# A change to a kernel

A Trainium2 kernel in raw Bass. Each change is traced through the code before it is run; then its result is given, and at the end why.

## The inputs

From the reference program:

~~~python
D_MODEL = 1024
BATCH = 1
SEQ = 1024
DEPTH = 1
DEC_BATCH = 1
DEC_SEQ = 64
PAST_LEN = 2048
CHUNK = 64
Q_BLOCK = 128
MIX_WIDTH = D_MODEL
DIFF_WIDTH = MIX_WIDTH // 2
SB_WIDTH = MIX_WIDTH - DIFF_WIDTH
DIFF_HEADS = 4
DIFF_QK_DIM = 64
DIFF_V_DIM = DIFF_WIDTH // DIFF_HEADS
DIFF_QK_WIDTH = DIFF_HEADS * 2 * DIFF_QK_DIM
SB_HEADS = 8
SB_HEAD_DIM = SB_WIDTH // SB_HEADS
IN_WIDTH = 2 * DIFF_QK_WIDTH + DIFF_WIDTH + 3 * SB_WIDTH
D_FF = -(-8 * D_MODEL // (3 * 256)) * 256
RMS_EPS = 1e-6
NEG_INF = -1e30
kernel_name = 'hymba_diff_stickbreak_stream_step'
_drawn_inputs = setup_inputs
def setup_inputs(seed: int = 0) -> dict:
    key = jax.random.key(seed)
    ks = jax.random.split(key, 20)
    f32 = jnp.float32
    nrm = lambda k, shape, scale: jax.random.normal(k, shape, f32) * scale
    return {
        'x_prompt': nrm(ks[0], (BATCH, SEQ, D_MODEL), 1.0),
        'x_sample': nrm(ks[1], (DEC_BATCH, DEC_SEQ, D_MODEL), 1.0),
        'cache_diff_k': nrm(ks[2], (DEPTH, DEC_BATCH, PAST_LEN, DIFF_HEADS, 2 * DIFF_QK_DIM), 1.0),
        'cache_diff_v': nrm(ks[3], (DEPTH, DEC_BATCH, PAST_LEN, DIFF_HEADS, DIFF_V_DIM), 1.0),
        'cache_sb_k': nrm(ks[4], (DEPTH, DEC_BATCH, PAST_LEN, SB_HEADS, SB_HEAD_DIM), 1.0),
        'cache_sb_v': nrm(ks[5], (DEPTH, DEC_BATCH, PAST_LEN, SB_HEADS, SB_HEAD_DIM), 1.0),
        'norm_attn_g': 1.0 + nrm(ks[6], (DEPTH, D_MODEL), 0.02),
        'w_in': nrm(ks[7], (DEPTH, D_MODEL, IN_WIDTH), D_MODEL ** -0.5),
        'lambda_q1': nrm(ks[8], (DEPTH, DIFF_QK_DIM), 0.1),
        'lambda_k1': nrm(ks[9], (DEPTH, DIFF_QK_DIM), 0.1),
        'lambda_q2': nrm(ks[10], (DEPTH, DIFF_QK_DIM), 0.1),
        'lambda_k2': nrm(ks[11], (DEPTH, DIFF_QK_DIM), 0.1),
        'diff_subln_g': 1.0 + nrm(ks[12], (DEPTH, DIFF_V_DIM), 0.02),
        'w_out': nrm(ks[13], (DEPTH, MIX_WIDTH, D_MODEL), MIX_WIDTH ** -0.5),
        'norm_ffn_g': 1.0 + nrm(ks[14], (DEPTH, D_MODEL), 0.02),
        'w_gate': nrm(ks[15], (DEPTH, D_MODEL, D_FF), D_MODEL ** -0.5),
        'w_up': nrm(ks[16], (DEPTH, D_MODEL, D_FF), D_MODEL ** -0.5),
        'w_down': nrm(ks[17], (DEPTH, D_FF, D_MODEL), D_FF ** -0.5),
        'norm_final_g': 1.0 + nrm(ks[18], (D_MODEL,), 0.02),
    }
def setup_inputs(seed=0):
    import zlib
    import numpy as np
    out = dict(_drawn_inputs(seed))
    spreads = {}
    factors = {'norm_attn_g': 2.734,
     'lambda_k1': 8.0,
     'lambda_q2': 8.0,
     'diff_subln_g': 6.046,
     'norm_ffn_g': 4.566,
     'norm_final_g': 8.402,
     'cache_diff_k': 8.0,
     'cache_diff_v': 8.0}
    for name, (base, spread) in spreads.items():
        noise = np.random.default_rng([zlib.crc32(name.encode()), seed]).standard_normal(out[name].shape)
        drawn = base * np.exp(spread * noise) if base else spread * noise
        out[name] = __import__('jax').numpy.asarray(drawn.astype(out[name].dtype))
    for name, factor in factors.items():
        out[name] = (out[name] * factor).astype(out[name].dtype)
    return out
~~~

## The kernel

This version passes the check below. Parts that the changes do not touch are left out, as marked.

~~~python
import itertools
import math
from contextlib import ExitStack
import concourse.bass as bass
from concourse import mybir
F32 = mybir.dt.float32
F32R = mybir.dt.float32r
ALU = mybir.AluOpType
ACT = mybir.ActivationFunctionType
AX = mybir.AxisListType
P = 128
CHUNK = 64
# ... lines 13 to 29 left out
def project(nc, t):
    tiles = token_tiles(t["seq"], t["dec"])
    dec = t["dec"]
    NT, T = len(tiles), t["seq"] + dec
    D = t["x_prompt"].shape[1]
# ... lines 35 to 37 left out
    with ExitStack() as ctx:
# ... lines 39 to 46 left out
        squares = sbuf("squares", [P, D])
        g_sb = sbuf("g_sb", [P, D])
# ... lines 49 to 51 left out
        nT_hi = sbuf("nT_hi", [P, KD, T + dec], F32R)
        nT_lo = sbuf("nT_lo", [P, KD, T], F32R)
# ... lines 54 to 56 left out
        out_sb = t["staging"][:, 0:4 * BANK].rearrange("p (s n) -> p s n", n=BANK)
# ... lines 58 to 70 left out
        w_lo_done = sem("w_lo_done")
# ... lines 72 to 77 left out
        early = g_sb[:, 0:6 * CHUNK].rearrange("p (j n) -> p j n", n=CHUNK)
# ... lines 79 to 83 left out
        def _(sp):
            def load_w(g):
                if g >= 2:
                    sp.wait_ge(w_lo_done, lo_parts(g - 2, KD))
                    sp.wait_ge(w_lo_first, KD // 2)
                sp.dma_start(w_raw[:, g % 2], w_in[:, :, g * BANK:(g + 1) * BANK]).then_inc(w_loaded[g % 2], 16)
            for i in range(NT):
# ... lines 91 to 95 left out
                if i == 0:
                    sp.dma_start(g_sb[:], t["norm_attn_g"].partition_broadcast(P)).then_inc(g_loaded, 16)
# ... lines 98 to 109 left out
            for slot, kind in zip(t["raw_order"], "qk"):
                sp.dma_start(t["staging"][:, slot * BANK:(slot + 1) * BANK].rearrange("p (i n) -> p i n", n=P),
# ... lines 112 to 114 left out
        def _(pool):
            def split_w(g):
                for k in range(0, KD, 1 if g else 2):
# ... lines 118 to 120 left out
                    nc.gpsimd.tensor_tensor(w_lo[g % 2][:, k], w_raw[:, g % 2, k],
                                            w_hi[g % 2][:, k].bitcast(F32), ALU.subtract).then_inc(w_lo_done, 1)
# ... lines 123 to 132 left out
        def _(act):
            def square(i):
                n = tiles[i][1]
                act.wait_ge(x_loaded[i % 3], 16 * (i // 3 + 1))
                norm_rows_act(nc, act, x_sb[0:n, i % 3], squares[0:n], sumsq[0:n, i:i + 1], squared, i)
# ... lines 138 to 170 left out
        def _(dve):
# ... lines 172 to 177 left out
            def norm(i):
# ... lines 179 to 184 left out
                nc.vector.scalar_tensor_tensor(xn[0:n, i % 2], x_sb[0:n, i % 3], rstd[0:n, i:i + 1], g_sb[0:n],
                                               ALU.mult, ALU.mult).then_inc(normed, 1)
            def split_n(i):
                t0, n = tiles[i]
                for j in range(2):
                    q = 2 * i + j
                    dve.wait_ge(n_hi, q + 1)
                    dst = nT_hi[:, 4 * j:4 * j + 4, T:T + n] if i == NT - 1 else nT_lo[:, 4 * j:4 * j + 4, t0:t0 + n]
# ... lines 193 to 225 left out
        def _(pe):
# ... lines 227 to 238 left out
            def multiply_sample(g):
                m = g * NT + NT - 1
                wide, narrow = ps_proj[:, m % 4], ps_proj[0:dec, m % 4]
                for k in range(KD):
                    both = nT_hi[:, k, T - dec:T + dec]
# ... lines 244 to 252 left out
            for g in range(NG):
                for i in range(NT):
# ... lines 255 to 267 left out
                    for k in range(KD):
                        if i == 0 and g == 0 and k % 2:
                            pe.wait_ge(w_lo_first, k // 2 + 1)
                        elif i == 0:
                            pe.wait_ge(w_lo_done, lo_parts(g, k + 1))
# ... lines 273 to 290 left out
def attend(nc, t):
    seq, dec, past = t["seq"], t["dec"], t["past"]
    NU, ND, SPU = 8, 4, 5
    NSTEP, SB0 = NU * SPU, ND * SPU
# ... lines 295 to 325 left out
    def blocks(x):
# ... lines 327 to 331 left out
    def groups(x):
        sizes = (4, 4, 3, 3, 3) if is_sample(x) else (3, 3, 3) if is_diff(x) else (4, 4, 4, 4, 2)
        ends = list(itertools.accumulate(sizes))
        return [blocks(x)[b - a:b] for a, b in zip(sizes, ends)]
# ... lines 336 to 350 left out
    for u in range(NU):
# ... lines 352 to 400 left out
    with ExitStack() as ctx:
# ... lines 402 to 420 left out
        raw = t["staging"][:].rearrange("p (s i n) -> p s i n", s=RAW, n=P)
# ... lines 422 to 472 left out
        def _(sp):
# ... lines 474 to 562 left out
            for i in iterations:
# ... lines 564 to 566 left out
                if i % SPU == 1 and 0 <= (i + 4) // SPU < NU:
# ... lines 568 to 570 left out
                if i == NSTEP - 1:
                    sp.wait_ge(wo_lo_done, 2 * KD)
                    sp.wait_ge(prep_turned, PREPS * NU)
                    sp.wait_ge(shifted, VPIECES * (NU - ND))
# ... lines 575 to 709 left out
        def _(dve):
# ... lines 711 to 828 left out
            def split_w_out(n):
                k, j = divmod(n, 2)
                e = raw_of["wout", n]
                if n == 0:
                    dve.wait_ge(scored, seg0[SPU * (NU - 1)])
# ... lines 834 to 1010 left out
def mix(nc, t):
    tiles = token_tiles(t["seq"], t["dec"])
    NT = len(tiles)
    D = t["x_prompt"].shape[1]
# ... lines 1015 to 1017 left out
    HK = KD // 2
    wo_hi, wo_lo = t["wo_hi"], t["wo_lo"]
    lam = t["lam"]
    with ExitStack() as ctx:
# ... lines 1022 to 1036 left out
        g_sb = sbuf("g3", [P, D])
# ... lines 1038 to 1070 left out
        def _(sp):
# ... lines 1072 to 1079 left out
            sp.dma_start(g_sb[:], t["norm_ffn_g"].partition_broadcast(P)).then_inc(g_loaded, 16)
# ... lines 1081 to 1149 left out
        def _(dve):
            def combine(i):
# ... lines 1152 to 1154 left out
                squares = squares_m[0:n]
# ... lines 1156 to 1161 left out
                nc.vector.tensor_tensor(squares, d, d, ALU.mult).then_inc(combined, 1)
                dve.wait_ge(combined, 5 * i + 1)
                nc.vector.tensor_reduce(head_sq[0:n, i], squares.rearrange("p (h v) -> p h v", h=NH),
# ... lines 1165 to 1195 left out
            def norm(i):
                n = tiles[i][1]
                dve.wait_ge(rstd_done, 2 * (i + 1))
                nc.vector.scalar_tensor_tensor(xn[0:n], h_ring[0:n, i % 3], rstd[0:n, i:i + 1], g_sb[0:n],
# ... lines 1200 to 1255 left out
                for j in range(2):
                    m = 2 * i + j
                    if m >= 4:
                        pe.wait_ge(h_added, m - 3)
                    for k in range(KD):
                        out = ps_h[0:n, m % 4]
                        if i == NT - 1:
                            wide, both = ps_h[:, m % 4], mT_hi[:, i % 2, k]
                            b_hi, b_lo = (x[:, k, j * BANK:(j + 1) * BANK] for x in (wo_hi, wo_lo))
                            if k == 0:
                                nc.tensor.matmul(wide, both, b_hi, start=True, stop=False)
                                nc.tensor.matmul(out, both[:, 0:n], b_lo, start=False, stop=False)
                            else:
                                nc.tensor.matmul(out, both[:, 0:n], b_lo, start=False, stop=False)
                                last = nc.tensor.matmul(wide, both, b_hi, start=False, stop=(k == KD - 1))
                            continue
                        b_hi, b_lo = (x[:, k, j * BANK:(j + 1) * BANK] for x in (wo_hi, wo_lo))
                        nc.tensor.matmul(out, mT_hi[:, i % 2, k, 0:n], b_hi, start=(k == 0), stop=False)
                        nc.tensor.matmul(out, mT_hi[:, i % 2, k, 0:n], b_lo, start=False, stop=False)
                        last = nc.tensor.matmul(out, mT_lo[:, i % 2, k, 0:n], b_hi, start=False, stop=(k == KD - 1))
                    last.then_inc(multiplied, 1)
                    if j == 0 and i == 0:
                        turn_m(1)
                    if j == 0 and i >= 1:
                        turn_n(i - 1)
            turn_n(NT - 1)
def load_pair(t, sp, u, dst):
    w = t["w_up" if u % 2 else "w_gate"].rearrange("(k p) n -> p k n", p=P)
    c = u // 2 * 2 * P
    sp.dma_start(dst, w[:, :, c:c + 2 * P]).then_inc(t["pair_loaded"][u % 2], 16)
def feed(nc, t):
    seq, dec = t["seq"], t["dec"]
    tiles = token_tiles(seq, dec)
    NT, T = len(tiles), seq + dec
    D = t["x_prompt"].shape[1]
    KD = D // P
    HK = KD // 2
    TH = t["half"]
    near = seq - TH
    CW = TH // 2
    WIDTH = HK * TH
    NF = t["w_gate"].shape[1] // P
    NU = NF
    NPROD = 7
    M = NPROD * NU
    RING = 6
    G = NF // 2
    NY = 2 * NT
    AREAS = 7
    with ExitStack() as ctx:
        def sbuf(name, shape, dtype=F32):
            return ctx.enter_context(nc.sbuf_tensor(name, shape, dtype))
        def psum(name, shape):
            return ctx.enter_context(nc.psum_tensor(name, shape, F32))
        def sem(name):
            return ctx.enter_context(nc.semaphore(name))
        staging, shared, blocks, raw_n, spare = t["staging"], t["shared"], t["blocks"], t["raw_n"], t["spare"]
        part_late = sbuf("part_late", [P, 2 * WIDTH], F32R)
        areas = t["areas"] + [part_late[:]]
        part_hi, part_lo = ([x[:, s * WIDTH:(s + 1) * WIDTH].rearrange("p (k n) -> p k n", k=HK) for x in areas]
                            for s in range(2))
        IN_SHARED = (shared.shape[1] - 6 * WIDTH) // (2 * HK * P)
        ring_more = sbuf("ring_more", [P, (RING - IN_SHARED) * 2 * HK * P], F32R)
        def ring_slot(s):
            x, s = (shared[:, 6 * WIDTH:], s) if s < IN_SHARED else (ring_more, s - IN_SHARED)
            return [x[:, (2 * s + a) * HK * P:(2 * s + a + 1) * HK * P].rearrange("p (k n) -> p k n", k=HK)
                    for a in range(2)]
        ring = [ring_slot(s) for s in range(RING)]
        aux = sbuf("aux", [P, TH + HK * P])
        first = aux[:, 0:TH]
        s4 = aux[:, TH:].rearrange("p (k n) -> p k n", n=P)
        s1, s2 = (staging[:, 2 * D + a * HK * P:2 * D + (a + 1) * HK * P].rearrange("p (k n) -> p k n", k=HK)
                  for a in range(2))
        pair_raw = t["pair_raw"]
        gate = blocks[:, 3 * WIDTH:3 * WIDTH + 4 * TH].rearrange("p (b n) -> p b n", n=TH)
        hidden = blocks[:, 4 * WIDTH:4 * WIDTH + 4 * TH].rearrange("p (b n) -> p b n", n=TH)
        ps = psum("ps_up", [P, 4, 2, BANK])
        ps_y = ps[:].rearrange("p a b n -> p (a b) n")
        def bank(u, s):
            return ps[:, (NPROD * u + s) % 4, :, 0:CW]
# ... lines 1336 to 1350 stand in the diff
            return x[:, hi:hi + T + dec], x[:, lo:lo + T - dec], x[:, w_hi:w_hi + D], x[:, w_lo:w_lo + D]
        sumsq = sbuf("sumsq4", [P, NT])
        ms = sbuf("ms4", [P, NT])
        rstd = sbuf("rstd4", [P, NT])
        n_hi, n_lo, sums = t["n_hi"], t["n_lo"], t["sums"]
        pair_loaded = t["pair_loaded"]
        w_sums = sem("w_sums")
        w_hi_done = sem("w_hi_done4")
        w_lo_done = sem("w_lo_done4")
        multiplied = sem("multiplied4")
        first_done = sem("first_done")
        gate_done = sem("gate_done")
        c11_done = sem("c11_done")
        p165_done = sem("p165_done")
        p16_done = sem("p16_done")
        p167_done = sem("p167_done")
        c22_done = sem("c22_done")
        c21_done = sem("c21_done")
        c12_done = sem("c12_done")
        hidden_done = sem("hidden_done")
        hidden_stored = sem("hidden_stored")
        hT_loaded = [sem(f"hT_loaded{i}") for i in range(2)]
        wd_loaded = [sem(f"wd_loaded{i}") for i in range(2)]
        f_hi = sem("f_hi")
        h_lo = sem("h_lo")
        h_lo_s = sem("h_lo_s")
        wd_lo_done = sem("wd_lo_done")
        h_loaded = [sem(f"h_back{i}") for i in range(NT)]
        g_loaded = sem("g_loaded4")
        y_done = sem("y_done")
        y_added = sem("y_added")
        lows_added = sem("lows_added4")
        squared = sem("squared4")
        rstd_done = sem("rstd_done4")
        y_normed = sem("y_normed")
        y_stored = sem("y_stored")
        block = ctx.enter_context(nc.Block())
        def raw_parts(u):
            x = pair_raw[u % 2]
            return x[:, 0:HK, 0:P], x[:, HK:, 0:P], x[:, 0:HK, P:], x[:, HK:, P:]
        def product_source(m):
            u, s = divmod(m, NPROD)
            a11, a12, a21, a22 = raw_parts(u)
            return ((a11, 0), (a12, 0), (s2, 2), (s1, 1), (a21, 3), (a22, 0), (s4, 4))[s]
        def done(u, s):
            return NPROD * u + s + 1
        @block.sync
        def _(sp):
            def load(u):
                if u == 1:
                    sp.wait_ge(n_lo, 3)
                    sp.wait_ge(sums, 6)
                elif u >= 2:
                    sp.wait_ge(w_lo_done, NPROD * (u - 2) + 6)
                    sp.wait_ge(w_sums, 4 * (u - 1))
                load_pair(t, sp, u, pair_raw[u % 2])
            def store_hidden(p):
                sp.wait_ge(hidden_done, p + 1)
                dst = t["hT_dram"].rearrange("(f p) n -> p f n", p=P)[:, 2 * p:2 * p + 2]
# ... lines 1410 to 1416 stand in the diff
                if f == 2:
                    sp.wait_ge(hidden_stored, 16 * (NU // 2))
                if f >= 3:
                    sp.wait_ge(h_lo, f - 1)
# ... lines 1421 to 1426 stand in the diff
                    sp.wait_ge(wd_lo_done, f - 1)
                sp.dma_start(wd_raw(f), t["w_down"][f * P:(f + 1) * P, :]).then_inc(wd_loaded[f % 2], 16)
            def load_h(i):
                t0, n = tiles[i]
                if i == 0:
                    sp.wait_ge(n_lo, AREAS)
                if i == 4:
                    sp.wait_ge(w_lo_done, M)
                if i == 6:
                    sp.wait_ge(hidden_done, NU // 2)
                if i == 8:
                    sp.wait_ge(hidden_stored, 16 * (NU // 2))
                sp.wait_ge(t["h_stored"][i % 3], 16 * (i // 3 + 1))
                sp.dma_start(h_all[0:n, i], t["h_dram"][t0:t0 + n, :]).then_inc(h_loaded[i], 16)
            load(1)
            for p in range(NU // 2):
                for u in (2 * p + 2, 2 * p + 3):
                    if u < NU:
                        load(u)
                if p == NU // 2 - 1:
                    for i in range(4):
                        load_h(i)
                    load_f(0)
                    load_h(4)
                    load_h(5)
                    load_f(1)
                store_hidden(p)
            for i in range(6, NT):
                load_h(i)
            for f in range(2, NF):
                load_f(f)
            sp.wait_ge(h_lo, NF)
            sp.dma_start(g_sb, t["norm_final_g"].partition_broadcast(P)).then_inc(g_loaded, 16)
            for i in range(NT):
                n = tiles[i][1]
                sp.wait_ge(y_normed, i + 1)
                sp.dma_start(split_rows(tiles, t["y_prompt"], t["y_sample"], i), h_all[0:n, i]) \
                    .then_inc(y_stored, 16)
            sp.wait_ge(y_stored, 16 * NT)
        @block.gpsimd
        def _(pool):
            for m in range(M):
                pool.wait_ge(w_hi_done, m + 1)
                w_hi, w_lo = ring[m % RING]
                nc.gpsimd.tensor_tensor(w_lo, product_source(m)[0], w_hi.bitcast(F32),
                                        ALU.subtract).then_inc(w_lo_done, 1)
            for f in range(NF):
                hT_hi, hT_lo, w_hi, w_lo = area(f)
                pool.wait_ge(f_hi, 2 * f + 1)
                nc.gpsimd.tensor_tensor(hT_hi[:, T:], hT_raw(f)[:, seq:], hT_hi[:, seq:T].bitcast(F32),
                                        ALU.subtract).then_inc(h_lo_s, 1)
                nc.gpsimd.tensor_tensor(hT_lo, hT_raw(f)[:, 0:seq], hT_hi[:, 0:seq].bitcast(F32),
                                        ALU.subtract).then_inc(h_lo, 1)
                pool.wait_ge(f_hi, 2 * f + 2)
                nc.gpsimd.tensor_tensor(w_lo, wd_raw(f), w_hi.bitcast(F32), ALU.subtract).then_inc(wd_lo_done, 1)
            for i in range(NT):
                n = tiles[i][1]
                pool.wait_ge(squared, i + 1)
                rstd_pool(nc, pool, ms[0:n, i:i + 1], sumsq[0:n, i:i + 1], rstd[0:n, i:i + 1],
                          t["neg_half"][0:n, 0:1], D, rstd_done, i)
        @block.scalar
        def _(act):
            def split_w(m):
                u, s = divmod(m, NPROD)
                src, needs = product_source(m)
                act.wait_ge(pair_loaded[u % 2], 16 * (u // 2 + 1))
                if needs:
                    act.wait_ge(w_sums, 4 * u + needs)
                if m == IN_SHARED:
                    for i in range(3):
                        act.wait_ge(t["h_stored"][i], 16 * len(range(i, NT, 3)))
                if m >= RING:
                    act.wait_ge(multiplied, m - RING + 1)
                nc.scalar.copy(ring[m % RING][0], src).then_inc(w_hi_done, 1)
            def split_n(k):
                src = (spare, raw_n[0][0], raw_n[0][1], raw_n[1][0], raw_n[1][1])[k - 2]
                if k < 6:
                    act.wait_ge(sums, (4, 3, 5, 6)[k - 2])
                nc.scalar.copy(part_hi[k], src).then_inc(n_hi, 1)
            def keep_first(u):
# ... lines 1507 to 1513 left out
            def split_f(f):
                hT_hi, _, w_hi, _ = area(f)
                if f < AREAS:
                    act.wait_ge(multiplied, done(NU - 1, f))
                else:
                    act.wait_ge(y_done, NY * ((f - AREAS) // 2 + 1))
                act.wait_ge(hT_loaded[hT_place(f)], 16 * hT_count(f))
                nc.scalar.copy(hT_hi[:, 0:T], hT_raw(f)).then_inc(f_hi, 1)
# ... lines 1522 to 1529 left out
            for n in range(M):
                u, s = divmod(n, NPROD)
# ... lines 1532 to 1535 left out
                if n + RING - 2 < M:
# ... lines 1537 to 1542 left out
            for i in range(NT):
                n = tiles[i][1]
                act.wait_ge(y_added, NY * (G - 1) + 2 * (i + 1))
                norm_rows_act(nc, act, h_all[0:n, i], squares[0:n], sumsq[0:n, i:i + 1], squared, i)
        @block.vector
        def _(dve):
# ... lines 1549 to 1569 left out
            def sum_w(u, k):
# ... lines 1571 to 1573 left out
                if u and k != 2:
                    dve.wait_ge(w_lo_done, NPROD * (u - 1) + (4, 3, None, 7)[k])
                if k in (1, 3):
                    dve.wait_ge(w_sums, 4 * u + (1 if k == 1 else 2))
                if k == 2:
                    dve.wait_ge(w_sums, 4 * u + 1)
                dst, x, y, op = ((s1, a21, a22, ALU.add), (s2, s1, a11, ALU.subtract),
                                 (a21, a11, a21, ALU.subtract), (s4, a12, s2, ALU.subtract))[k]
                nc.vector.tensor_tensor(dst, x, y, op).then_inc(w_sums, 1)
# ... lines 1583 to 1636 left out
            def final_norm(i):
                n = tiles[i][1]
                dve.wait_ge(rstd_done, 2 * (i + 1))
                nc.vector.scalar_tensor_tensor(h_all[0:n, i], h_all[0:n, i], rstd[0:n, i:i + 1], g_sb[0:n],
# ... lines 1641 to 1650 left out
            for u in range(NU):
# ... lines 1652 to 1657 left out
                elif u + 1 < NU:
# ... lines 1659 to 1667 left out
                if u + 1 < NU:
                    sum_w(u + 1, 2)
                sum_1674(u)
                if u + 1 < NU:
# ... lines 1672 to 1685 left out
        def _(pe):
            def product(u, s):
                m = NPROD * u + s
                if m >= 4:
                    old, r = divmod(m - 4, NPROD)
# ... lines 1691 to 1694 left out
                pe.wait_ge(w_lo_done, m + 1)
# ... lines 1696 to 1705 left out
            def free_bank(y):
                if y < 2:
                    pe.wait_ge(c22_done, NU)
                elif y < 4:
                    pe.wait_ge(p167_done, NU)
                elif y < 6:
                    pe.wait_ge(c21_done, NU)
                elif y < 8:
                    pe.wait_ge(c12_done, NU)
# ... lines 1715 to 1746 left out
            for u in range(NU):
                for s in range(NPROD):
# ... lines 1749 to 1751 left out
def encoder_step(nc, t):
    D = t["x_prompt"].shape[1]
    tiles = token_tiles(t["seq"], t["dec"])
    T = t["seq"] + t["dec"]
    with (
        nc.sbuf_tensor("ident", [P, P], F32) as ident,
        nc.sbuf_tensor("neg_half", [P, 4], F32) as neg_half,
        nc.sbuf_tensor("lam", [P, 8], F32) as lam,
        nc.semaphore("lam_dve") as lam_dve,
        nc.sbuf_tensor("staging", [P, 3 * D], F32) as staging,
        nc.sbuf_tensor("shared", [P, 2 * D * D // P], F32R) as shared,
# ... lines 1763 to 1770 left out
    ):
# ... lines 1772 to 1774 left out
        t.update(lam_dve=lam_dve)
        t.update(ident=ident, neg_half=neg_half, lam=lam, staging=staging, shared=shared)
        half = D // 2
        t["md"] = staging[:, 0:D].rearrange("p (s n) -> p s n", s=2)
        t["ms_raw"] = staging[:, D:2 * D].rearrange("p (s k n) -> p s k n", s=2, n=P)
        t["m1"] = staging[0:t["dec"], 2 * D:2 * D + half]
        t["squares_m"] = staging[:, 2 * D + half:3 * D]
        t["mixedT"] = nc.dram_tensor("mixedT", (half, T), F32, kind="Internal").ap()
# ... lines 1783 to 1786 left out
        t["h_dram"] = nc.dram_tensor("h_dram", (T, D), F32, kind="Internal").ap()
        t["hT_dram"] = nc.dram_tensor("hT_dram", (t["w_gate"].shape[1], T), F32, kind="Internal").ap()
# ... lines 1789 to 1806 left out
        TH, HK = T // 2, D // P // 2
        WIDTH = HK * TH
        with (
            nc.sbuf_tensor("blocks", [P, 5 * WIDTH], F32) as blocks,
            nc.sbuf_tensor("parts_early", [P, 6 * WIDTH], F32R) as parts_early,
        ):
            def block_of(i):
                return blocks[:, i * WIDTH:(i + 1) * WIDTH].rearrange("p (k n) -> p k n", k=HK)
            t["raw_n"] = [[block_of(3), block_of(4)], [block_of(0), block_of(1)]]
            t["spare"], t["blocks"], t["half"] = block_of(2), blocks, TH
# ... lines 1817 to 1821 left out
            t["pair_raw"] = [staging[:, 0:2 * D].rearrange("p (k n) -> p k n", k=D // P),
                             blocks[:, 2 * WIDTH:2 * WIDTH + 2 * D].rearrange("p (k n) -> p k n", k=D // P)]
# ... lines 1824 to 1836 left out
    seq, dec, past, D = xp.shape[1], xs.shape[1], ck.shape[2], xp.shape[2]
# ... lines 1838 to 1879 left out
~~~

## The check

Each version is built for the chip and then run in the instruction-level simulator with its race detector on. The run must end, and the outputs must be finite and agree with the reference within bounds. A version can fail by a data race, a semaphore race, a deadlock, NaN or inf, wrong values, a read of memory that it has not written, or a refusal by the build. The simulator fills memory that was never written with NaN and refuses most reads of bytes that still belong to an earlier tile.

## Change 1, to the kernel above

~~~diff
--- before.py
+++ after.py
@@ -1336,15 +1336,15 @@
         def two(x):
             return x.rearrange("p (c n) -> p c n", c=2)
         h_all = blocks[:, 0:NT * D].rearrange("p (i n) -> p i n", n=D)
-        squares, g_sb = staging[:, 0:D], staging[:, D:2 * D]
+        squares, g_sb = staging[:, 2 * D:3 * D], staging[:, D:2 * D]
         def hT_place(f):
             return 1 if f and f % 2 == 0 else 0
         def hT_count(f):
             return f // 2 if hT_place(f) else (f + 3) // 2
         def hT_raw(f):
-            return blocks[:, NT * D:NT * D + T] if hT_place(f) else staging[:, D:D + T]
+            return blocks[:, NT * D:NT * D + T] if hT_place(f) else staging[:, 0:T]
         def wd_raw(f):
-            return aux[:, 0:D] if f % 2 else staging[:, 0:D]
+            return aux[:, 0:D] if f % 2 else staging[:, 2 * D:3 * D]
         def area(f):
             x = areas[f % AREAS]
             hi, lo, w_hi, w_lo = itertools.accumulate((0, T + dec, T - dec, D))
@@ -1410,7 +1410,8 @@
                 sp.dma_start(dst, hidden.rearrange("p (f b) n -> p f (b n)", f=2)).then_inc(hidden_stored, 16)
             def load_f(f):
                 if f == 0:
-                    sp.wait_ge(w_lo_done, M)
+                    sp.wait_ge(w_lo_done, NPROD * (NU - 2) + 6)
+                    sp.wait_ge(w_sums, 4 * (NU - 1))
                 if f == 1:
                     sp.wait_ge(h_lo, f)
                     sp.wait_ge(h_lo_s, f)
@@ -1421,6 +1422,8 @@
                     sp.wait_ge(h_lo_s, f - 1)
                 sp.wait_ge(hidden_stored, 16 * (f // 2 + 1))
                 sp.dma_start(hT_raw(f), t["hT_dram"][f * P:(f + 1) * P, :]).then_inc(hT_loaded[hT_place(f)], 16)
+                if f == 0:
+                    sp.wait_ge(w_lo_done, NPROD * (NU - 1) + 4)
                 if f == 1:
                     sp.wait_ge(p16_done, NU)
                 if f >= 2:
~~~

### Trace

1. The diff, in order.
 - `squares` moves from staging[0:1024] to staging[2048:3072]; `g_sb` stays at [1024:2048].
 - `hT_raw`, place 0, moves from staging[1024:2112] to [0:1088].
 - `wd_raw`, even f, moves from staging[0:1024] to [2048:3072].
 - `load_f(0)` waits for `w_lo_done` 146 and `w_sums` 84, where it waited for `w_lo_done` 154.
 - Between the two DMAs of `load_f(0)` a wait for `w_lo_done` 7*21+4 = 151 is added.

2. Sizes: D=1024, T=1088, TH=544, WIDTH=2176, D_FF=2816, NF=NU=22, M=154, NT=9. `staging` has 3072 columns: `pair_raw[0]` is [0:2048], `s1` is [2048:2560], `s2` is [2560:3072]. Every new slice fits, no allocation grows, and operands remain fp32 SBUF slices of the same width.

3. Does the first DMA of `load_f(0)` overwrite a live `pair_raw[0]`? Its last user is u=20. `product_source` uses the raw pair in s=0,1,4,5, so Pool's last such read is m=145, counted by 146. ACT's copies precede it through `w_hi_done`. DVE's four sums for u=20 bring `w_sums` to 84. Both are awaited, so columns [0:1088] are free.

4. Is hT_dram ready for f=0? The unchanged wait is `hidden_stored` 16. The guard by which DVE reuses `hidden` is left out. The change touches neither that wait nor the order of the SP queue, and the stores for pairs 0 to 9 are already issued there.

5. Did wait 154 protect later SP loads? `load_h(4)` writes blocks[4096:5120], over `pair_raw[1]` from 4352, and carries its own `w_lo_done` M wait. `load_h(5)` follows it. This closes. No cycle appears either: 151 needs only the products of u=21 up to s=3, whose raw pair was loaded at p=9.

6. The second DMA of `load_f(0)` writes [2048:3072], which is all of `s1` and `s2`. Who reads them for u=21?
 - Pool and ACT, s=2 (`s2`, m=149) and s=3 (`s1`, m=150): covered by 151.
 - DVE `sum_w(21, 1)` reads `s1` and writes `s2`; product s=2 needs `w_sums` 4*21+2 = 86, so this is covered.
 - DVE `sum_w(21, 3)` is `(s4, a12, s2, ALU.subtract)`: it reads `s2` and brings `w_sums` to 88.

7. Is `sum_w(21, 3)` finished when 151 arrives? Only product s=6 needs four sums, `(s4, 4)`, which is m=153 and count 154. Counts up to 151 require at most 86 sums. The SP's own `w_sums` wait is 84. The ring wait for m=150 is `multiplied` 145, the product u=20, s=4. The old bound of 154 did cover the s4 sum; the new one does not.

8. Might DVE queue order supply the edge? `sum_w(u + 1, 2)` is followed by `sum_1674(u)` and another `if u + 1 < NU:` whose body is left out. The k=3 sum waits for `w_lo_done` 147 and `w_sums` 86, so it is later than the 86 that the DMA path depends on. Nothing printed leads from its completion to m=150. ACT's intermediate lines are partly left out, but its printed waits in `split_w` give no such edge. The DMA write of [2560:3072] and DVE's read of `s2` are therefore unordered.

9. Later `load_f` calls: f=1 reuses [0:1088] after `h_lo` 1 and `h_lo_s` 1; f=3 waits for both at 2. Even `wd_raw` at f=2 waits for `wd_lo_done` 1, which covers Pool's f=0 read. `squares` now sits on even `wd_raw`; ACT writes it after the last group's `y_added`, whose matmuls use the parts made from f=20. No fresh gap appears in the printed lines.

10. `g_sb` at [1024:2048] now overlaps `hT_raw` [1024:1088]. Those 64 columns are read by Pool's `hT_raw(f)[:, seq:]` subtraction, counted by `h_lo_s`, while the `g_sb` DMA waits only for `h_lo` 22. Previously those columns were at [2048:2112], outside `g_sb`. The later `h_lo` instruction follows on the same queue, yet the Trainium skill's GPSIMD page says consecutive Pool instructions are not a barrier between cores. Since each instruction joins all eight cores and each core goes in order, this one is weaker.

11. The strongest finding is step 7: a DMA overwrites `s2` with no printed edge from the DVE subtraction that reads it. A race report on staging is expected ahead of any wrong value. The remaining doubt is an edge in left-out ACT or DVE lines.

Verdict before the run: it fails with a data race (chance of passing: 14 in 100).

### Result

The version failed with a data race.

~~~text
RaceCondition: Single-core race (core 0)
READ(staging) without proper synchronization with prior op WRITE(staging) that updates wd_loaded0 to 16, but this READ only waited on wd_loaded0 >= 0. The prior op is SDMA packets on HWDGE queue of SP (qSPDynamicHW) engines 0,1,2,3,4,5,6,7,8,9,10,11,12,13,14,15 (#376 on engine 0).
Prior Instruction I-9266 :  SP DMACopy wait:S[w_lo_done4]>=151 out=[dt.float32@staging_set+2048:[[3072, 128], [1, 1024]]] in=[dt.float32@in_w_down_set:[[1024, 128], [1, 1024]]] queue=qSPDynamicHW mode=Copy oob_is_err=True cce_op=AluOpType.bypass single_packet=False ant_dge_precooked=True  update:S[wd_loaded0]+=16
Current Instruction I-11308 : DVE TensorTensor wait:S[w_sums]>=86 out=[dt.float32@aux_set+544:[[1056, 128], [1, 512]]] in=[dt.float32@blocks_set+5376:[[10880, 128], [256, 4], [1, 128]], dt.float32@staging_set+2560:[[3072, 128], [1, 512]]] op=AluOpType.subtract  update:S[w_sums]++1
~~~

## Trying a fix

Step 7 found it: I-9266, the `w_down` DMA into staging 2048:3072, waits for `w_lo_done` 151, while I-11308, `sum_w(21, 3)`, reads `s2` at 2560. The DMA needs `w_sums` 88. Step 10's `g_sb` overlap likewise lacks a wait for `h_lo_s` 22.

~~~diff
--- before.py
+++ after.py
@@ -1425,4 +1425,5 @@
                 if f == 0:
                     sp.wait_ge(w_lo_done, NPROD * (NU - 1) + 4)
+                    sp.wait_ge(w_sums, 4 * NU)
                 if f == 1:
                     sp.wait_ge(p16_done, NU)
@@ -1460,4 +1461,5 @@
                 load_f(f)
             sp.wait_ge(h_lo, NF)
+            sp.wait_ge(h_lo_s, NF)
             sp.dma_start(g_sb, t["norm_final_g"].partition_broadcast(P)).then_inc(g_loaded, 16)
             for i in range(NT):
~~~

Count 88 includes the last read of `s2`, and `h_lo_s` 22 the last Pool read of columns 1024:1088. The original wait for 154 already required all 88 sums through `s4`, and Pool issues its last `h_lo_s` before its last `h_lo`, so neither wait can close a new cycle. No allocation changes. A left-out reader of staging is the remaining risk. Chance of passing: 90 in 100.

The patched version passed the check.

The run confirms that waiting for `w_sums` 88 closes the reported race; the patched version was not run on a chip. The patch cures that fault. Count 88 covers only DVE's reads of `s2`; the ACT and Pool reads for product s=2 are covered by the wait for `w_lo_done` 151. It gives up the overlap of the f=0 `w_down` DMA with the last sum. The `h_lo_s` hunk was not run alone, so its need is unproven; by step 10's own argument, `h_lo` 22 already implies it.

## Why change 1 failed

The rule comes from the code and the message: a DMA that overwrites scratch must be ordered after every earlier reader and writer of those bytes, on every engine. Before the change, the DMAs of `load_f(0)` wrote only staging[0:2112], so neither touched `s2`, and their wait for M = 154 implied all four sums of u=21 through ACT's copy of `s4`. The change moved the `w_down` DMA onto `s2` and awaited only 151, which does not imply the fourth sum. A chip could be harmed as well: the Trainium skill's overview says engines run in parallel and synchronize only through semaphores, so `w_down` data could enter `s4` (not run).

The trace in hindsight. The forecast was right, and by the real cause. Steps 6 and 7 decided it, and their counts hold when recounted.

Step 8 left a doubt about edges in left-out DVE and ACT lines; the message settles it, showing the subtraction unordered with the DMA. Step 4 rested on a left-out guard of `hidden`, which the change does not touch.

The second suspicion, in step 10, was never reported by a run. The patched version waits for `h_lo_s` there as well, so its pass does not show whether the overlap was a fault. For the chip, step 10's own argument orders it: each core takes its share in order and the later `h_lo` joins all eight.

To carry over. When a change moves a DMA destination onto scratch or lowers the count that the DMA awaits, list every earlier reader and writer of that scratch on each engine, and check that each is ordered before the DMA. The one missed here is a DVE sum needed only by a later product.
